# A change to a kernel

A Trainium2 kernel in raw Bass. Each change is traced through the code before it is run; then its result is given, and at the end why.

## The inputs

From the reference program:

~~~python
D_MODEL = 1024
BATCH = 1
SEQ = 512
DEPTH = 2
N_MIXERS = 2
N_POOL_LAYERS = (DEPTH + N_MIXERS - 1) // N_MIXERS
N_MLA_LAYERS = DEPTH // N_MIXERS
EXPAND = 2
POOL_WIDTH = EXPAND * D_MODEL
POOL_WINDOWS = (2, 4, 8, 16)
N_POOL_GROUPS = len(POOL_WINDOWS)
POOL_GROUP = POOL_WIDTH // N_POOL_GROUPS
N_HEADS = 16
QK_NOPE_DIM = 128
QK_ROPE_DIM = 64
QK_HEAD_DIM = QK_NOPE_DIM + QK_ROPE_DIM
V_HEAD_DIM = 128
Q_LORA_RANK = 384
KV_LORA_RANK = 256
MLA_WIDTH = N_HEADS * V_HEAD_DIM
MLA_IN_WIDTH = Q_LORA_RANK + KV_LORA_RANK + QK_ROPE_DIM + MLA_WIDTH
ROPE_THETA = 10000.0
Q_BLOCK = 128
EPS = 1e-6
DEPTH_2 = 1
ATT_PATTERNS = ((128, 1), (512, 4), (2048, 16))
ATT_GROUPS = len(ATT_PATTERNS)
ATT_HEADS = 8
ATT_HEAD_DIM = 64
ATT_WIDTH = ATT_HEADS * ATT_HEAD_DIM
ATT_BLOCK = 128
RWKV_WIDTH = D_MODEL
RWKV_HEAD_DIM = 64
RWKV_HEADS = RWKV_WIDTH // RWKV_HEAD_DIM
DECAY_LORA = 64
AAA_LORA = 64
GATE_LORA = 160
D_FF = 2816
CONV_WIDTH = 3
N_BRANCHES = 2
RMS_EPS = 1e-6
def setup_inputs(seed=0):
    out = dict(first_inputs(seed))
    for name, value in second_inputs(seed + 1).items():
        if name != "x":
            out[name + "_2"] = value
    return out
def setup_inputs(seed=0):
    import zlib
    import numpy as np
    out = dict(_drawn_inputs(seed))
    spreads = {}
    factors = {'pool_norm': 3.812,
     'pool_scale': 6.007,
     'mla_norm': 8.0,
     'mla_q_norm': 8.0,
     'mla_kv_norm': 8.0,
     'b_ada_2': 2.833,
     'norm1_w_2': 6.232,
     'b_gate_2': 8.0,
     'w2_2': 173.986,
     'a0_2': 8.0,
     'k_k_2': 200.0,
     'k_a_2': 8.0,
     'lnx_w_2': 200.0,
     'lnx_b_2': 200.0,
     'norm2_w_2': 29.568,
     'conv_b_2': 64.0,
     'w0_2': 7.651,
     'w_att_out_2': 2.76}
    for name, (base, spread) in spreads.items():
        noise = np.random.default_rng([zlib.crc32(name.encode()), seed]).standard_normal(out[name].shape)
        drawn = base * np.exp(spread * noise) if base else spread * noise
        out[name] = __import__('jax').numpy.asarray(drawn.astype(out[name].dtype))
    for name, factor in factors.items():
        out[name] = (out[name] * factor).astype(out[name].dtype)
    return out
~~~

## The kernel

This version passes the check below. Parts that the changes do not touch are left out, as marked.

~~~python
from contextlib import ExitStack, nullcontext
import numpy as np
import concourse.bass as bass
from concourse import mybir
P = 128
S = 512
D = 1024
DT = D // P
EPS = 1e-6
POOL_WINDOWS = (2, 4, 8, 16)
PAD = 16
HEADS = 16
# ... lines 13 to 18 left out
ATT_HEADS, ATT_DIM = 8, 64
# ... lines 20 to 28 left out
DOWN_K = (8, 8, 6)
# ... lines 30 to 40 left out
AX = mybir.AxisListType
ds = bass.ds
# ... lines 43 to 48 left out
for _name, _rows in VEC_ROWS:
# ... lines 50 to 55 left out
STRIP0 = {}
for _name, _n, _m in STREAM:
    STRIP0[_name] = sum(n * m for _, n, m in STREAM[:len(STRIP0)])
FILLS = {"pool": (12,) * 4, "pool_out": (2,) * 4, "lat": (2, 1, 2, 1), "mz": (4,) * 4, "heads": (16,) * 4,
         "mla_out": (2,) * 4, "att": (9,) * 4, "lora": (1, 0, 1, 1), "rkv": (8, 8, 8, 0), "mix": (8,) * 4,
         "wo": (2,) * 4, "up": (11,) * 4, "down": (2,) * 4}
FILL0 = {}
for _name, _n, _m in STREAM:
    FILL0[_name] = tuple(sum(FILLS[p][b] for p, _, _ in STREAM[:len(FILL0)]) for b in range(4))
ADA_W = 128
# ... lines 66 to 77 stand in the diff
        return (i * 2 + (before + 1)) * 16
    if j % 2 == 0 and STRIP0[ph] > STRIP0["rkv"]:
        before += PAIRS
    return (i * (m // 2) + before) * 16
# ... lines 82 to 123 left out
def build(nc, a, out):
    with ExitStack() as ctx:
# ... lines 126 to 128 left out
        def sem(name):
            if name not in sems:
                sems[name] = ctx.enter_context(nc.semaphore(name))
            return sems[name]
        bank = [ctx.enter_context(nc.psum_tensor(f"bank{b}", [P, S], F32)) for b in range(8)]
        scratch = nc.dram_tensor("stat_scratch", [4, S * ATT_HEADS], F32, kind="Internal").ap()
        raw = [sb(f"raw{b}", [P, 2048]) for b in range(2)]
        whi = [sb(f"whi{b}", [P, 2048], F32R) for b in range(2)]
        wlo = [sb(f"wlo{b}", [P, 2048], F32R) for b in range(2)]
        xT = sb("xT", [P, DT * S])
        hbuf = sb("hbuf", [P, 2 * DT * S], F32R)
        sq = sb("sq", [P, 2 * S])
        hf = sb("hf", [P, 2 * S])
        inv = sb("inv", [P, S])
        vec = sb("vec", [P, VEC_ALL])
        ident = sb("ident", [P, P])
        ones = sb("ones", [P, P])
# ... lines 146 to 156 left out
        ada, gain1, gain2 = cinv[:, 0:48], cinv[:, 48:56], cinv[:, 56:64]
        spare = sb("spare", [P, 1])
        eps_c = sb("eps_c", [P, 1])
# ... lines 160 to 163 left out
        def tile(buf, i):
            return buf[:, i * S:(i + 1) * S]
        def dtile(buf, i):
            return buf[:, ds(i * S, S)]
        def col(name, i):
            return vec[:, VEC0[name] + i:VEC0[name] + i + 1]
# ... lines 170 to 209 left out
        with ExitStack() as st:
# ... lines 211 to 225 left out
            with ExitStack() as st2:
                yr = sb("yr", [P, PAIRS * S], F32, st2)
                with ExitStack() as st3:
# ... lines 229 to 262 left out
                    IW = [tile(sq, h) for h in range(2)]
                    IU = [tile(hf, h) for h in range(2)]
# ... lines 265 to 279 left out
        V, A, G, M = nc.vector, nc.scalar, nc.gpsimd, nc.tensor
        products_done, raw_split = sem("products_done"), sem("raw_split")
        raw_loaded = [sem(f"raw_loaded{b}") for b in range(2)]
        evac = [sem(f"bank_taken{b}") for b in range(4)]
# ... lines 284 to 287 left out
        def out_tile_taken(ph, t):
            b = (t // 2 % 2) * 2 + t % 2
            return evac[b], fill(ph, b) + t // 4 + 1
# ... lines 291 to 367 left out
                    sp.wait_ge(sem("norm.lo"), NORM0["n_kv"]["lo"] + 2)
# ... lines 369 to 403 left out
        def _(pool):
# ... lines 405 to 443 left out
            for ph, n, m in STREAM:
                with phase_loop(pool, n) as i:
                    for j in range(m):
                        s = STRIP0[ph] + i * m + j
                        par = j % 2
                        _, K, W = strip_source(ph, i, j)
                        pool.wait_ge(raw_loaded[par], loaded_value(ph, i, j, m))
                        pool.wait_ge(products_done, done_value(s, 1) - 4)
# ... lines 452 to 454 left out
                        if ph == "heads" and j == 0:
# ... lines 456 to 463 left out
                            for r_, h_, l_ in parts:
                                last = G.tensor_tensor(l_, r_, f32(h_), ALU.subtract)
                            last.then_inc(raw_split, 1)
# ... lines 467 to 469 left out
                        G.tensor_tensor(l, r, f32(h), ALU.subtract).then_inc(raw_split, 1)
                    if ph == "heads":
                        for q in range(ADA_N):
                            if q == 0:
                                pool.wait_ge(sem("ada.col"), i + 1)
                            pool.wait_ge(sem("ada.c"), i * ADA_N + q + 1)
                            take_wait()
                            buf = adaw[q % 3]
                            for half in (4 * ADA_W, 2 * ADA_W, ADA_W):
                                pool.drain()
                                to = buf[:, 0:half] if half > ADA_W else adaacc[:, q * ADA_W:(q + 1) * ADA_W]
# ... lines 481 to 535 stand in the diff
        lat_out = [(tile(latH, d), tile(latL, d)) for d in range(5)]
# ... lines 537 to 549 stand in the diff
                    if half_at is not None and k + 1 == half_at:
                        mm.then_inc(products_done, 1)
                return mm
            def strip_ready(s):
                pe.wait_ge(raw_split, split_value(s))
            def bank_free(ph, b, n):
                if isinstance(n, int) and fill(ph, b) + n == 0:
                    return
# ... lines 558 to 568 stand in the diff
                    for nn in range(2):
                        for half in range(2):
                            strip_ready(STRIP0[ph] + i * 4 + nn * 2 + half)
                            for j in range(2):
                                b = nn * 2 + j
                                if half == 0:
                                    bank_free(ph, b, i)
                                product(bank[b][:, :], half, 256, j * P, P, acts[half * 8:half * 8 + 8],
                                        first=(half == 0), last=(half == 1)).then_inc(products_done, 1)
            pe.wait_ge(sem("consts"), 1)
            pe.wait_ge(sem("x_loaded"), 16)
            for d in range(DT):
                if d >= 2:
                    pe.wait_ge(sem("xt.taken"), d - 1)
# ... lines 583 to 585 left out
                mm.then_inc(sem("xt.t"), 1)
# ... lines 587 to 592 left out
            for g in range(4):
                s0 = STRIP0["pool"] + g * 6
                for j in range(4):
                    two_tiles("pool", s0 + j, j % 2, 3 * g + j // 2, h_out,
                              ready=(sem("norm.lo"), NORM0["n_pool"]["lo"] + 1) if g == 0 and j == 0 else None)
                for j in range(2):
                    two_tiles("pool", s0 + 4 + j, j, 3 * g + 2, pool_acts,
                              ready=(sem("pool.lo"), 4 * g + 1) if j == 0 else None)
            out_product("pool_out", [(tile(y1H, k), tile(y1L, k)) for k in range(16)], sem("pool.ylo"))
            pe_norm(pe, "n_mla", DT)
            for j in range(4):
                s, par, w = STRIP0["lat"] + j, j % 2, LAT[j][1]
                ready = (sem("norm.lo"), NORM0["n_mla"]["lo"] + 1) if j == 0 else None
# ... lines 606 to 618 left out
            pe.wait_ge(sem("norm.lo"), NORM0["n_q"]["lo"] + 3)
            pe.wait_ge(sem("norm.lo"), NORM0["n_kv"]["lo"] + 2)
# ... lines 621 to 623 left out
            with pe.Fori(0, 8) as i:
# ... lines 625 to 659 left out
                def scores(u):
# ... lines 661 to 664 left out
                    dst = score_bank[u % 3]
# ... lines 666 to 700 left out
                pe.wait_ge(sem("ada.acc"), i * ADA_N + (ADA_N + 3))
                bank_free("heads", 3, i * 2 + 1)
                for t in range(6):
                    mm = M.matmul(bank[3][:, t:t + 1], adaacc[:, t * P:(t + 1) * P], ones[:, 0:1],
                                  start=True, stop=True)
# ... lines 706 to 713 stand in the diff
                for kind in range(2):
                    for j in range(2):
                        two_tiles("att", sg + kind * 2 + j, j, 3 * g + kind, h_out,
                                  ready=(sem("norm.lo"), NORM0["n_1"]["lo"] + 1) if g == 0 and kind == 0 and j == 0 else None)
                for j in range(2):
                    strip_ready(sg + 4 + j)
                    for hv in range(2):
                        b = j * 2 + hv
                        bank_free("att", b, 3 * g + 2)
                        for t in range(2):
                            blk = hv * 2 + t
                            dst = bank[b][:, t * 256:(t + 1) * 256]
                            for k in range(DT):
# ... lines 727 to 730 left out
                                wh, wl = whi[j][:, k * 256:(k + 1) * 256], wlo[j][:, k * 256:(k + 1) * 256]
# ... lines 732 to 734 left out
                        mm.then_inc(products_done, 1)
# ... lines 736 to 739 left out
                def scores(u):
                    h, blocks = units[u]
                    U = units_before + u
                    if U >= 2:
                        pe.wait_ge(sem("att.exp"), U - 1)
                    dst, rows = bank[4 + U % 2], slice((h % 2) * 64, (h % 2) * 64 + 64)
                    for qb, kb0, nk, c0 in att_rows(blocks):
                        w = nk * P
                        mask = neg_dil[:, :] if g == 2 else neg_band[:, (2 - nk) * P:2 * P]
                        base = (h // 2) * S
# ... lines 750 to 753 left out
                def turned(u):
                    U = units_before + u
# ... lines 756 to 762 left out
                def values(u):
                    h, blocks = units[u]
                    U = units_before + u
# ... lines 766 to 863 left out
                tiles = {"D": IN4, "N4": IN4, "Z": IN4, "DA": IA4, "A4": IA4, "N2": IA8, "A8": IA8,
                         "A2": IE, "E": IE, "U": IU, "W": IW}
# ... lines 866 to 910 left out
            def solution(p, c):
# ... lines 912 to 916 left out
                mm.then_inc(sem("sq.sa"), 1)
            def state_result(p, par, c):
                cs = slice(c * P, (c + 1) * P)
                pe.wait_ge(sem("sq.se"), p * 4 + c + 1)
                if c < 3:
                    M.matmul(bank[6][:, 0:64], bN[par][:, cs], sapad[:, 0:64], start=True, stop=True,
                             skip_group_check=True)
                    M.matmul(bank[6][:, 64:P], bN[par][:, cs], sapad[:, 192:256], start=False, stop=True,
                             skip_group_check=True)
                    for h in range(2):
                        mm = M.matmul(bank[6][:, h * 64:h * 64 + 64], kN[par][:, cs],
                                      vpad[par][:, c * 256 + h * 192:c * 256 + h * 192 + 64],
                                      start=False, stop=True, skip_group_check=True)
                    if c > 0:
                        mm = M.matmul(bank[6][:, 0:P], ident[:, :], state[:, :], start=False, stop=True,
                                      skip_group_check=True)
                    mm.then_inc(sem("sq.s"), 1)
                for h in range(2):
                    mm = M.matmul(bank[7][:, cs], sapad[:, h * P:(h + 1) * P], Gqb[h][:, cs], start=False,
                                  stop=True, skip_group_check=True)
                if c == 3:
                    mm.then_inc(sem("sq.y"), 1)
            def gate(p):
# ... lines 940 to 949 left out
                M.matmul(bank[5][:, :], same[64][:, :], kN[par][:, :], start=True, stop=True).then_inc(sem("gn.v"), 1)
            def pair(p, par, follows, more):
                grams(p, par, follows)
# ... lines 953 to 961 stand in the diff
                solution(p, 1)
                state_result(p, par, 1)
                right_side(p, par, 2)
# ... lines 965 to 967 left out
                state_result(p, par, 2)
# ... lines 969 to 996 left out
            with pe.Fori(0, 4) as i:
# ... lines 998 to 1000 left out
                pe.wait_ge(sem("mx.lo"), 12)
# ... lines 1002 to 1006 left out
                    two_tiles("wo", STRIP0["wo"] + i * 2 + j, j, i, mix_acts)
            pe_norm(pe, "n_2", DT)
            with pe.Fori(0, 11) as i:
                for j in range(2):
                    two_tiles("up", STRIP0["up"] + i * 2 + j, j, i, h_out,
                              ready=(sem("norm.lo"), NORM0["n_2"]["lo"] + 1) if j == 0 else None)
            pe.wait_ge(sem("up.lo"), FT)
            with pe.Fori(0, 2) as i:
                for nn in range(2):
                    for kk_ in range(3):
                        j6 = nn * 3 + kk_
                        k0 = sum(DOWN_K[:kk_])
                        acts = [(tile(fH, k), tile(fL, k)) for k in range(k0, k0 + DOWN_K[kk_])]
                        strip_ready(STRIP0["down"] + i * 6 + j6)
                        for j in range(2):
                            b = nn * 2 + j
                            if kk_ == 0:
                                bank_free("down", b, i)
# ... lines 1025 to 1036 stand in the diff
        @block.scalar
        def _(act):
            act.wait_ge(sem("vecrow_zero"), 1)
            for row, n, w, src in vec_dmas:
                c0 = row // P * P
                act.dma_start(vecrow[row % P:row % P + n, c0:c0 + w], src).then_inc(sem("vec_loaded"), 16)
            for d in range(DT):
                act.wait_ge(sem("xt.t"), d + 1)
                A.copy(xt[d], bank[5 + d % 2][:, :]).then_inc(sem("xt.taken"), 1)
            def product_ready(s, half):
                act.wait_ge(products_done, done_value(s, half))
            act.drain()
            act_norm(act, "n_pool", xt, D, lambda e, d: e.wait_ge(sem("xt.taken"), d + 1), h_out)
            for g in range(4):
                s0 = STRIP0["pool"] + 6 * g
                for t in range(4):
# ... lines 1053 to 1056 left out
                    A.copy(upad[n % 2][:, PAD:PAD + S], bank[t][:, :]).then_inc(evac[t], 1)
# ... lines 1058 to 1062 left out
            act_norm(act, "n_mla", xt, D, lambda e, d: e.wait_ge(*out_tile_taken("pool_out", d)), h_out)
            act.wait_ge(sem("norm.lo"), NORM0["n_mla"]["lo"] + DT)
# ... lines 1065 to 1067 left out
            for t, (s, half, b) in enumerate(((0, 0, 0), (0, 1, 1), (1, 0, 2), (1, 1, 3), (2, 1, 0))):
                product_ready(s0 + s, half)
                A.copy(lat_t[t], bank[b][:, :]).then_inc(evac[b], 1)
            act.wait_ge(sem("trig.r"), 1)
            A.activation(sinT[:, :], tile(ang, 0), ACT.Sin).then_inc(sem("trig.s"), 1)
            A.activation(tile(ang, 1), tile(ang, 0), ACT.Sin, scale=0.5).then_inc(sem("trig.s"), 1)
# ... lines 1074 to 1083 left out
            act.wait_ge(sem("norm.lo"), NORM0["n_kv"]["lo"] + 2)
            act.wait_ge(sem("krope"), 1)
            score_bank, turn_bank = (bank[4], bank[5], bank[0]), (bank[6], bank[1])
            with act.Fori(0, 8) as i:
                sq_ = STRIP0["heads"] + i * 2
                product_ready(sq_, 0)
                for h in range(2):
                    A.copy(tile(qT, h), bank[h][:, :]).then_inc(evac[h], 1)
                product_ready(sq_ + 1, 0)
                for h, b in ((0, 3), (1, 0)):
                    A.activation(tile(kT, h), bank[b][:, :], ACT.Copy, scale=QK_SCALE).then_inc(evac[b], 1)
                product_ready(sq_ + 1, 1)
                for b in (1, 2):
                    A.copy(vN[:, (b - 1) * 512:b * 512], bank[b][:, :]).then_inc(evac[b], 1)
# ... lines 1098 to 1110 left out
                def upper_part(h):
                    act.wait_ge(sem("m.y"), i * 2 + h + 1)
                    A.copy(dtile(y2H, i * 2 + h), dtile(zm, i * 2 + h)).then_inc(sem("m.hi"), 1)
# ... lines 1114 to 1117 left out
                        exponentials(u + 2)
                    take_turned(u)
                    if u == 6:
                        upper_part(0)
# ... lines 1122 to 1129 stand in the diff
                sg = STRIP0["att"] + g * 6
                for kind, dst in ((0, aq), (1, ak)):
                    for t in range(4):
                        product_ready(sg + kind * 2 + t // 2, t % 2)
                        o, x = tile(dst, t), bank[t][:, :]
                        if g:
                            o, x = o.rearrange("p (b q) -> p b q", b=4), x.rearrange("p (q b) -> p b q", b=4)
                        A.activation(o, x, ACT.Copy, scale=ATT_DIM ** -0.5 if kind == 0 else 1.0)\
# ... lines 1138 to 1141 left out
                for j in range(2):
                    for hv in range(2):
# ... lines 1144 to 1146 left out
                        for par in range(2):
                            cp = A.copy(av6[:, 2 * hv:2 * hv + 2, 2 * j:2 * j + 2, par, par, :], x[:, :, :, par, :])
                        cp.then_inc(evac[b], 1)
                units = att_units(g)
                def take_pair(u):
                    h = units[u][0]
                    act.wait_ge(sem("att.pv"), units_before + u + 1)
                    A.copy(tile(num[g], h // 2), bank[7][:, :]).then_inc(sem("att.num"), 1)
                def pair_ends(u):
                    return units[u][0] % 2 == 1 and (u + 1 == len(units) or units[u + 1][0] != units[u][0])
                for u in range(len(units) + 2):
                    if u < len(units):
                        h, blocks = units[u]
                        U = units_before + u
# ... lines 1161 to 1263 left out
            def pair(p, par, more):
# ... lines 1265 to 1289 left out
                act.wait_ge(sem("sq.y"), p + 1)
                A.activation(aT[par][:, :], bank[7][:, :], ACT.Copy, scale=SCAN_SCALE ** -2).then_inc(sem("gn.y"), 1)
# ... lines 1292 to 1294 left out
                A.activation(kN[par][:, :], rT[par][:, :], ACT.Square).then_inc(sem("gn.q"), 1)
# ... lines 1296 to 1314 left out
            act.wait_ge(sem("norm.lo"), NORM0["n_1"]["lo"] + DT)
            for k in range(12):
                src, dst = (tile(at, k), tile(atH, k)) if k < 4 else (tile(yr, k - 4), tile(rH, k - 4))
                A.copy(dst, src).then_inc(sem("mx.hi"), 1)
            with act.Fori(0, 4) as i:
                s0 = STRIP0["mix"] + i * 4
                for j, buf in enumerate((sq, hf)):
                    for half in range(2):
                        act.wait_ge(sem("mx.lo2"), i * 2 + 1)
# ... lines 1324 to 1330 stand in the diff
                s0 = STRIP0["up"] + i * 2
                for t in range(4):
                    act.wait_ge(sem("up.conv"), i * 4 + t + 1)
                    product_ready(s0 + t // 2, t % 2)
                    A.copy(cpad[t % 2][:, 2:2 + S], bank[t][:, :]).then_inc(evac[t], 1)
# ... lines 1336 to 1342 stand in the diff
                if t >= 2:
                    act.wait_ge(sem(f"out_stored{t % 2}"), 16)
                A.copy(yout[t % 2][:, half * S:(half + 1) * S], bank[4 + q % 2][:, :]).then_inc(sem("fin.out"), 1)
        @block.vector
        def _(dve):
            def product_ready(s, half):
                dve.wait_ge(products_done, done_value(s, half))
            def split(hi, lo, x):
                V.tensor_copy(hi, x)
# ... lines 1352 to 1372 left out
            V.tensor_scalar(neg_dil[:, :], tmp_mask[:, :], BIG, -BIG, ALU.mult, ALU.add).then_inc(sem("masks"), 1)
            dve.wait_ge(sem("vec.t"), 1)
            V.tensor_copy(vec[:, :], bank[4][:, 0:VEC_ALL]).then_inc(sem("vec.ready"), 1)
# ... lines 1376 to 1383 left out
            for g, w in enumerate(POOL_WINDOWS):
                s0 = STRIP0["pool"] + 6 * g
                for t in range(4):
# ... lines 1387 to 1401 left out
                    if g >= 1 and t == 0:
                        product_ready(s0 - 1, 1)
                    split(tile(poolH, t), tile(poolL, t), mean).then_inc(sem("pool.lo"), 1)
                    dve.drain()
                for t in range(4):
                    product_ready(s0 + 4 + t // 2, t % 2)
                    dve.wait_ge(evac[t], 3 * g + 2)
                    y = tmp[t % 2][:, 0:S]
                    V.scalar_tensor_tensor(y, bank[t][:, :], col("pool_scale", 4 * g + t), tile(zp, t),
                                           ALU.mult, ALU.mult).then_inc(evac[t], 1)
# ... lines 1412 to 1427 stand in the diff
            dve.drain()
            V.tensor_scalar(a0_, a0_, invf[:, 0:1], None, ALU.mult)
            dve.drain()
            V.tensor_scalar(a1_, a0_, 1.0 / (2.0 * np.pi), ROUND, ALU.mult, ALU.add)
            dve.drain()
            V.tensor_scalar(a1_, a1_, ROUND, None, ALU.subtract)
            for part in TWO_PI:
                dve.drain()
                V.scalar_tensor_tensor(a0_, a1_, -part, a0_, ALU.mult, ALU.add)
# ... lines 1437 to 1445 left out
            def rotate(x, t, turned, rows):
                V.tensor_tensor(t, x[0:rows, :], cosT[0:rows, :], ALU.mult)
                for q in range(0, rows, 32):
                    o = q ^ 32
                    last = V.tensor_tensor(turned[q:q + 32, :], x[o:o + 32, :], sinT[q:q + 32, :], ALU.mult)
# ... lines 1451 to 1464 left out
            with dve.Fori(0, 8) as i:
# ... lines 1466 to 1474 left out
                rotate(bank[2], tile(sq, 0), tile(sq, 1), P).then_inc(evac[2], 1)
                dve.drain()
                V.tensor_tensor(qrope[:, :], tile(sq, 0), tile(sq, 1), ALU.add).then_inc(sem("qrope"), 1)
# ... lines 1478 to 1493 left out
                def lower_part(h):
                    dve.wait_ge(sem("m.hi"), i * 2 + h + 1)
                    V.tensor_tensor(dtile(y2L, i * 2 + h), dtile(zm, i * 2 + h), f32(dtile(y2H, i * 2 + h)),
                                    ALU.subtract).then_inc(sem("m.lo"), 1)
# ... lines 1498 to 1506 left out
                        gated(0)
                lower_part(0)
                gated(1)
# ... lines 1510 to 1516 stand in the diff
            for gain, name, c0 in ((gain1, "norm1_w_2", DT), (gain2, "norm2_w_2", 4 * DT)):
# ... lines 1518 to 1527 stand in the diff
            for g in range(3):
                units = att_units(g)
                def maxima(u):
                    h, blocks = units[u]
                    U = units_before + u
# ... lines 1533 to 1535 left out
                    for run in runs:
                        qb, _, nk, c0 = run[0]
# ... lines 1538 to 1540 left out
                        last = V.tensor_reduce(nmax[:, m0:m0 + (n - 1) * ATT_HEADS + 1:ATT_HEADS], x, AX.X, ALU.max,
                                               negate=True)
                    last.then_inc(sem("att.max"), 1)
                def take_turned(u):
                    U = units_before + u
# ... lines 1546 to 1564 left out
            for g in range(3):
                last = V.tensor_tensor(facs[g], zden[:, :], negs[g], ALU.subtract)
# ... lines 1567 to 1577 left out
            for g in range(3):
                last = V.tensor_tensor(facs[g], facs[g], zden[:, :], ALU.mult)
# ... lines 1580 to 1682 left out
            def pair(p, par, follows, more):
# ... lines 1684 to 1702 left out
                for k, step in enumerate(INVERSE):
                    for h in range(2):
                        waited = False
                        for which, (_, _, by, to, part) in enumerate(step["mm"]):
# ... lines 1707 to 1713 left out
                            if to == "A2":
                                last = V.tensor_copy(IE[h][:, :], x)
                            else:
                                dst = columns(IU[h] if to == "+U" else IW[h], part)
                                last = V.tensor_tensor(dst, x, dst, ALU.add)
# ... lines 1719 to 1743 left out
            for k in range(12):
                src, hi, lo = (tile(at, k), tile(atH, k), tile(atL, k)) if k < 4 else \
                    (tile(yr, k - 4), tile(rH, k - 4), tile(rL, k - 4))
                dve.wait_ge(sem("mx.hi"), k + 1)
                V.tensor_tensor(lo, src, f32(hi), ALU.subtract).then_inc(sem("mx.lo"), 1)
            dve.drain()
            with dve.Fori(0, 4) as i:
                s0 = STRIP0["mix"] + i * 4
                for half in range(2):
                    dve.wait_ge(evac[half], fill("mix", half) + i * 2 + 1)
                    product_ready(s0 + 2, half)
                    V.tensor_tensor(tile(sq, half), bank[half][:, :], tile(sq, half), ALU.mult).then_inc(evac[half], 1)
                for half in range(2):
                    b = 2 + half
                    dve.wait_ge(evac[b], fill("mix", b) + i * 2 + 1)
                    product_ready(s0 + 3, half)
                    V.tensor_tensor(tile(hf, half), bank[b][:, :], tile(hf, half), ALU.mult).then_inc(evac[b], 1)
                    dve.drain()
                    V.tensor_tensor(tile(sq, half), tile(sq, half), tile(hf, half), ALU.add)
# ... lines 1763 to 1778 stand in the diff
            dve.drain()
            cw, cb = VEC0["conv_w_2"], VEC0["conv_b_2"]
            with dve.Fori(0, 11) as i:
                for t in range(4):
                    n = i * 2 + (FT if t >= 2 else 0) + t % 2
                    u, acc = cpad[t % 2], tile(sq if t < 2 else hf, t % 2)
                    wt = [vec[:, ds(n + (cw + 2 * FT * j), 1)] for j in range(3)]
# ... lines 1786 to 1790 left out
                    V.scalar_tensor_tensor(acc, u[:, 2:S + 2], wt[2], acc, ALU.mult, ALU.add)\
                        .then_inc(sem("up.conv"), 1)
                    if t >= 2:
                        j = t - 2
                        dve.drain()
                        dve.wait_ge(sem("up.silu"), i * 2 + j + 1)
                        V.tensor_tensor(acc, acc, tile(sq, j), ALU.mult)
# ... lines 1798 to 1812 stand in the diff
        "r_k_2", "lnx_w_2", "lnx_b_2", "w_att_out_2", "w_rwkv_out_2", "w_o_2", "norm2_w_2", "w_up_2", "conv_w_2",
        "conv_b_2", "w_down_2", "norm_f_w_2"]
def kernel(**inputs):
# ... lines 1816 to 1829 left out
~~~

## The check

Each version is built for the chip and then run in the instruction-level simulator with its race detector on. The run must end, and the outputs must be finite and agree with the reference within bounds. A version can fail by a data race, a semaphore race, a deadlock, NaN or inf, wrong values, a read of memory that it has not written, or a refusal by the build. The simulator fills memory that was never written with NaN and refuses most reads of bytes that still belong to an earlier tile.

## Change 1, to the kernel above

~~~diff
--- before.py
+++ after.py
@@ -66,12 +66,11 @@
 ADA_N = 6 * D // 8 // ADA_W
 RAW_CREDIT = 2
 SPLIT_CREDIT = 4
-NORMS = [("n_pool", DT, True), ("n_mla", DT, True), ("n_q", 3, True), ("n_kv", 2, True), ("n_fin", DT, False),
-         ("n_1", DT, True), ("n_2", DT, True), ("n_out", DT, False)]
-NORM0 = {}
-for _k, (_name, _, _) in enumerate(NORMS):
-    _all, _split = sum(n for _, n, _ in NORMS[:_k]), sum(n for _, n, o in NORMS[:_k] if o)
-    NORM0[_name] = {"sq": _all, "sum": _all, "hf": _all, "rms": _k, "hi": _split, "lo": _split}
+NORM_COUNTS = ("sq", "sum", "rms", "hf", "lo")
+NORMS = [("n_pool", DT, 1, 1, DT, DT), ("n_mla", DT, 1, 1, DT, DT), ("n_q", 3, 1, 1, 3, 3), ("n_kv", 2, 1, 1, 2, 2),
+         ("n_fin", 2 * DT, 2, 1, 0, 0), ("n_1", 0, 0, 1, DT, DT), ("n_2", DT, 1, 1, DT, DT), ("n_out", DT, 1, 1, DT, 0)]
+NORM0 = {row[0]: {c: sum(r[1 + n] for r in NORMS[:k]) for n, c in enumerate(NORM_COUNTS)}
+         for k, row in enumerate(NORMS)}
 def loaded_value(ph, i, j, m):
     before = STRIP0[ph] // 2 + j // 2 + 1
     if ph == "rkv" and j == 0:
@@ -481,55 +480,69 @@
                                 add = G.tensor_tensor(to, buf[:, 0:half], buf[:, half:2 * half], ALU.add)
                             add.then_inc(sem("ada.acc"), 1)
                             pool.drain()
-        def act_norm(act, name, srcs, width, src_ready, outs):
-            n = len(srcs)
-            for d in range(n):
+        def act_squares(act, name, srcs, src_ready, gains=None):
+            each = 2 if gains else 1
+            for d, x in enumerate(srcs):
                 src_ready(act, d)
-                if d >= 2:
-                    act.wait_ge(sem("norm.sum"), NORM0[name]["sum"] + d - 1)
-                A.activation(tile(sq, d % 2), srcs[d], ACT.Square).then_inc(sem("norm.sq"), 1)
-            act.wait_ge(sem("norm.sum"), NORM0[name]["sum"] + n)
-            A.activation(inv[:, :], bank[7][:, :], ACT.Sqrt, scale=1.0 / width, bias=eps_c[:, 0:1])\
-                .then_inc(sem("norm.rms"), 1)
-            if outs:
-                for d in range(n):
-                    act.wait_ge(sem("norm.hf"), NORM0[name]["hf"] + d + 1)
-                    A.copy(outs[d][0], tile(hf, d % 2)).then_inc(sem("norm.hi"), 1)
+                base = NORM0[name]["sq"] + each * d
+                for n in range(each):
+                    b = n if gains else d % 2
+                    if d >= (1 if gains else 2):
+                        act.wait_ge(sem("norm.acc"), base + n - 1)
+                    A.activation(tile(sq, b), x, ACT.Square, scale=gains[d] if n else 1.0)\
+                        .then_inc(sem("norm.sq"), 1)
+        def act_rms(act, name, width, out_, src):
+            act.wait_ge(sem("norm.sum"), NORM0[name]["sum"] + 1)
+            A.activation(out_, src, ACT.Sqrt, scale=1.0 / width, bias=eps_c[:, 0:1]).then_inc(sem("norm.rms"), 1)
+        def act_upper(act, name, outs, shifts=None):
+            for d, (hi, _) in enumerate(outs):
+                act.wait_ge(sem("norm.hf"), NORM0[name]["hf"] + d + 1)
+                if shifts is None:
+                    cp = A.copy(hi, tile(hf, d % 2))
+                else:
+                    cp = A.activation(hi, tile(hf, d % 2), ACT.Identity, bias=shifts[d])
+                cp.then_inc(sem("norm.hi"), 1)
+        def act_norm(act, name, srcs, width, src_ready, outs, shifts=None):
+            act_squares(act, name, srcs, src_ready)
+            act_rms(act, name, width, inv[:, :], bank[7][:, :])
+            act_upper(act, name, outs, shifts)
         def pe_norm(pe, name, n):
-            for d in range(n):
-                pe.wait_ge(sem("norm.sq"), NORM0[name]["sq"] + d + 1)
-                M.matmul(bank[7][:, :], ones[:, :], tile(sq, d % 2), start=(d == 0), stop=(d == n - 1))\
-                    .then_inc(sem("norm.sum"), 1)
-        def dve_norm(dve, name, srcs, gains, outs, shifts=None):
-            n = len(srcs)
+            pe.wait_ge(sem("norm.acc"), NORM0[name]["sq"] + n)
+            M.matmul(bank[7][:, :], ones[:, :], inv[:, :], start=True, stop=True).then_inc(sem("norm.sum"), 1)
+        def add_squares(dve, name, d, which=None):
+            dve.wait_ge(sem("norm.sq"), NORM0[name]["sq"] + (d if which is None else 2 * d + which) + 1)
+            acc, x = (tile(hf, 0) if which else inv[:, :]), tile(sq, d % 2 if which is None else which)
+            dve.drain()
+            add = V.tensor_tensor(acc, acc, x, ALU.add) if d else V.tensor_copy(acc, x)
+            add.then_inc(sem("norm.acc"), 1)
+        def dve_inverse(dve, name):
             dve.wait_ge(sem("norm.rms"), NORM0[name]["rms"] + 1)
             V.reciprocal(inv[:, :], inv[:, :])
             dve.drain()
-            if not outs:
-                for d in range(n):
-                    V.scalar_tensor_tensor(srcs[d], srcs[d], gains[d], inv[:, :], ALU.mult, ALU.mult)\
-                        .then_inc(sem("norm.hf"), 1)
-                return
+        def dve_split(dve, name, srcs, gains, outs, shifts=None):
+            n = len(srcs)
             def normed(d):
                 if d >= 2:
-                    dve.wait_ge(sem("norm.hi"), NORM0[name]["hi"] + d - 1)
-                if shifts is None:
-                    V.scalar_tensor_tensor(tile(hf, d % 2), srcs[d], gains[d], inv[:, :], ALU.mult, ALU.mult)\
-                        .then_inc(sem("norm.hf"), 1)
-                else:
-                    V.scalar_tensor_tensor(tile(hf, d % 2), srcs[d], gains[d], inv[:, :], ALU.mult, ALU.mult)
-                    dve.drain()
-                    V.tensor_scalar(tile(hf, d % 2), tile(hf, d % 2), shifts[d], None, ALU.add)\
-                        .then_inc(sem("norm.hf"), 1)
+                    dve.wait_ge(sem("norm.hi"), NORM0[name]["lo"] + d - 1)
+                V.scalar_tensor_tensor(tile(hf, d % 2), srcs[d], gains[d], inv[:, :], ALU.mult, ALU.mult)\
+                    .then_inc(sem("norm.hf"), 1)
             normed(0)
             for d in range(n):
                 if d + 1 < n:
                     normed(d + 1)
                 dve.drain()
-                dve.wait_ge(sem("norm.hi"), NORM0[name]["hi"] + d + 1)
-                V.tensor_tensor(outs[d][1], tile(hf, d % 2), f32(outs[d][0]), ALU.subtract)\
-                    .then_inc(sem("norm.lo"), 1)
-                dve.drain()
+                dve.wait_ge(sem("norm.hi"), NORM0[name]["lo"] + d + 1)
+                x, (hi, lo) = tile(hf, d % 2), outs[d]
+                low = V.tensor_tensor(lo, x, f32(hi), ALU.subtract) if shifts is None else \
+                    V.scalar_tensor_tensor(lo, x, shifts[d], f32(hi), ALU.add, ALU.subtract)
+                low.then_inc(sem("norm.lo"), 1)
+                dve.drain()
+        def dve_norm(dve, name, srcs, gains, outs, shifts=None, added=False):
+            if not added:
+                for d in range(len(srcs)):
+                    add_squares(dve, name, d)
+            dve_inverse(dve, name)
+            dve_split(dve, name, srcs, gains, outs, shifts)
         xt = [tile(xT, d) for d in range(DT)]
         h_out = [(hH[d], hL[d]) for d in range(DT)]
         lat_t = [tile(lat, d) for d in range(5)]
@@ -537,13 +550,11 @@
         cols = lambda name, n: [col(name, d) for d in range(n)]
         @block.tensor
         def _(pe):
-            def product(dst, slot, W, c0, cw, acts, first=True, last=True, ready=None, half_at=None):
+            def product(dst, slot, W, c0, cw, acts, first=True, last=True, half_at=None):
                 n = len(acts)
                 for k in range(n):
                     wh = whi[slot][:, k * W + c0:k * W + c0 + cw]
                     wl = wlo[slot][:, k * W + c0:k * W + c0 + cw]
-                    if ready is not None:
-                        pe.wait_ge(ready[0], ready[1] + k)
                     M.matmul(dst, wh, acts[k][0], start=(first and k == 0), stop=False)
                     M.matmul(dst, wh, acts[k][1], start=False, stop=False)
                     mm = M.matmul(dst, wl, acts[k][0], start=False, stop=(last and k == n - 1))
@@ -558,11 +569,24 @@
                 pe.wait_ge(evac[b], fill(ph, b) + n)
             def two_tiles(ph, s, par, n, acts, ready=None):
                 strip_ready(s)
+                if ready is not None:
+                    for j in range(2):
+                        bank_free(ph, par * 2 + j, n)
+                    for k in range(len(acts)):
+                        pe.wait_ge(ready[0], ready[1] + k)
+                        for j in range(2):
+                            dst, c0 = bank[par * 2 + j][:, :], k * 256 + j * P
+                            wh, wl = whi[par][:, c0:c0 + P], wlo[par][:, c0:c0 + P]
+                            M.matmul(dst, wh, acts[k][0], start=(k == 0), stop=False)
+                            M.matmul(dst, wh, acts[k][1], start=False, stop=False)
+                            mm = M.matmul(dst, wl, acts[k][0], start=False, stop=(k == len(acts) - 1))
+                            if k == len(acts) - 1:
+                                mm.then_inc(products_done, 1)
+                    return
                 for j in range(2):
                     b = par * 2 + j
                     bank_free(ph, b, n)
-                    product(bank[b][:, :], par, 256, j * P, P, acts, ready=ready if j == 0 else None)\
-                        .then_inc(products_done, 1)
+                    product(bank[b][:, :], par, 256, j * P, P, acts).then_inc(products_done, 1)
             def out_product(ph, acts, ready):
                 pe.wait_ge(ready, 16)
                 with pe.Fori(0, 2) as i:
@@ -706,8 +730,8 @@
                 mm.then_inc(sem("ada.col"), 1)
                 values(1)
             out_product("mla_out", [(y2H[:, k * S:(k + 1) * S], tile(y2L, k)) for k in range(16)], sem("m.lo"))
-            pe_norm(pe, "n_fin", DT)
-            pe_norm(pe, "n_1", DT)
+            pe_norm(pe, "n_fin", 2 * DT)
+            M.matmul(bank[6][:, :], ones[:, :], tile(hf, 0), start=True, stop=True).then_inc(sem("norm.sum"), 1)
             units_before = 0
             for g in range(3):
                 sg = STRIP0["att"] + g * 6
@@ -953,9 +977,9 @@
                 inverse(p, more)
                 right_side(p, par, 0)
                 solution(p, 0)
+                state_result(p, par, 0)
                 if more:
                     lora_products(p + 1)
-                state_result(p, par, 0)
                 right_side(p, par, 1)
                 if more:
                     key_norms(p + 1)
@@ -1025,12 +1049,13 @@
                             product(bank[b][:, :], j6 % 2, 256, j * P, P, acts, first=(kk_ == 0),
                                     last=(kk_ == 2)).then_inc(products_done, 1)
             pe_norm(pe, "n_out", DT)
-            pe.wait_ge(sem("norm.hf"), NORM0["n_out"]["hf"] + DT)
             for q in range(8):
                 t, half = q // 2, q % 2
                 if q >= 2:
                     pe.wait_ge(sem("fin.out"), q - 1)
                 for d in range(4):
+                    if q < 2:
+                        pe.wait_ge(sem("norm.hf"), NORM0["n_out"]["hf"] + half * 4 + d + 1)
                     mm = M.transpose(bank[4 + q % 2][:, d * P:(d + 1) * P],
                                      xT[:, (half * 4 + d) * S + t * P:(half * 4 + d) * S + (t + 1) * P], ident[:, :])
                 mm.then_inc(sem("fin.t"), 1)
@@ -1122,8 +1147,12 @@
                 act.wait_ge(sem("ada.col"), i + 2)
                 A.copy(ada[:, ds(i * 6, 6)], bank[3][:, 0:6]).then_inc(evac[3], 1)
                 upper_part(1)
-            act_norm(act, "n_fin", xt, D, lambda e, d: e.wait_ge(*out_tile_taken("mla_out", d)), None)
-            act_norm(act, "n_1", xt, D, lambda e, d: e.wait_ge(sem("norm.hf"), NORM0["n_fin"]["hf"] + d + 1), h_out)
+            act_squares(act, "n_fin", xt, lambda e, d: e.wait_ge(*out_tile_taken("mla_out", d)),
+                        cols("final_norm", DT))
+            act_rms(act, "n_fin", D, inv[:, :], bank[7][:, :])
+            act.wait_ge(sem("fin.ms"), 1)
+            act_rms(act, "n_1", D, tile(hf, 0), tile(hf, 1))
+            act_upper(act, "n_1", h_out, [ada[:, d:d + 1] for d in range(DT)])
             act.wait_ge(sem("norm.lo"), NORM0["n_1"]["lo"] + DT)
             units_before = 0
             for g in range(3):
@@ -1324,7 +1353,8 @@
                         product_ready(s0 + j, half)
                         A.activation(tile(buf, half), bank[2 * j + half][:, :], ACT.Sigmoid,
                                      bias=dcol("b_gate_2", i * 2 + (j * DT + half))).then_inc(evac[2 * j + half], 1)
-            act_norm(act, "n_2", xt, D, lambda e, d: e.wait_ge(*out_tile_taken("wo", d)), h_out)
+            act_norm(act, "n_2", xt, D, lambda e, d: e.wait_ge(*out_tile_taken("wo", d)), h_out,
+                     [ada[:, 3 * DT + d:3 * DT + d + 1] for d in range(DT)])
             act.wait_ge(sem("norm.lo"), NORM0["n_2"]["lo"] + DT)
             act.wait_ge(sem("up.zero"), 1)
             with act.Fori(0, 11) as i:
@@ -1336,7 +1366,7 @@
                     if t >= 2:
                         act.wait_ge(sem("up.conv"), i * 4 + t + 1)
                         A.activation(tile(sq, t - 2), tile(sq, t - 2), ACT.Silu).then_inc(sem("up.silu"), 1)
-            act_norm(act, "n_out", xt, D, lambda e, d: e.wait_ge(*out_tile_taken("down", d)), None)
+            act_norm(act, "n_out", xt, D, lambda e, d: e.wait_ge(*out_tile_taken("down", d)), [])
             for q in range(8):
                 t, half = q // 2, q % 2
                 act.wait_ge(sem("fin.t"), q + 1)
@@ -1412,16 +1442,20 @@
                     dve.drain()
                     split(tile(y1H, 4 * g + t), tile(y1L, 4 * g + t), y).then_inc(sem("pool.ylo"), 1)
                     dve.drain()
-            def residual(ph):
-                with dve.Fori(0, 2) as i:
-                    for nn in range(2):
-                        for j in range(2):
-                            product_ready(STRIP0[ph] + i * 4 + nn * 2 + 1, j)
-                            x = dtile(xT, i * 4 + nn * 2 + j)
-                            V.tensor_tensor(x, bank[nn * 2 + j][:, :], x, ALU.add).then_inc(evac[nn * 2 + j], 1)
-            residual("pool_out")
-            dve.drain()
-            dve_norm(dve, "n_mla", xt, cols("mla_norm", DT), h_out)
+            def residual(ph, strips, last, name, gate=None, squares=(None,)):
+                for t in range(DT):
+                    product_ready(STRIP0[ph] + t // 4 * 2 * strips + t // 2 % 2 * strips + last, t % 2)
+                    b = t // 2 % 2 * 2 + t % 2
+                    add = V.tensor_tensor(xt[t], bank[b][:, :], xt[t], ALU.add) if gate is None else \
+                        V.scalar_tensor_tensor(xt[t], bank[b][:, :], ada[:, gate + t:gate + t + 1], xt[t],
+                                               ALU.mult, ALU.add)
+                    add.then_inc(evac[b], 1)
+                    for d in [t - 1] * (t > 0) + [t] * (t == DT - 1):
+                        for which in squares:
+                            add_squares(dve, name, d, which)
+            residual("pool_out", 2, 1, "n_mla")
+            dve.drain()
+            dve_norm(dve, "n_mla", xt, cols("mla_norm", DT), h_out, added=True)
             dve.wait_ge(sem("pos_loaded"), 32)
             a0_, a1_, a2_ = [tile(ang, n) for n in range(3)]
             V.tensor_copy(a0_, posi[:, :])
@@ -1510,7 +1544,6 @@
                 dve.drain()
                 lower_part(1)
             dve.drain()
-            residual("mla_out")
             dve.wait_ge(evac[3], fill("heads", 3) + 16)
             V.tensor_tensor(ada[:, :], ada[:, :], vec[:, VEC0["b_ada_2"]:VEC0["b_ada_2"] + 48], ALU.add)
             dve.drain()
@@ -1518,10 +1551,20 @@
                 V.scalar_tensor_tensor(gain[:, :], ada[:, c0:c0 + DT], 1.0, vec[:, VEC0[name]:VEC0[name] + DT],
                                        ALU.add, ALU.mult)
             dve.drain()
-            dve_norm(dve, "n_fin", xt, cols("final_norm", DT), None)
-            dve.drain()
-            dve_norm(dve, "n_1", xt, [gain1[:, d:d + 1] for d in range(DT)], h_out,
-                     [ada[:, d:d + 1] for d in range(DT)])
+            residual("mla_out", 2, 1, "n_fin", squares=(0, 1))
+            dve_inverse(dve, "n_fin")
+            dve.wait_ge(sem("norm.sum"), NORM0["n_fin"]["sum"] + 2)
+            V.tensor_tensor(tile(hf, 1), bank[6][:, :], inv[:, :], ALU.mult)
+            dve.drain()
+            V.tensor_tensor(tile(hf, 1), tile(hf, 1), inv[:, :], ALU.mult).then_inc(sem("fin.ms"), 1)
+            for d in range(DT):
+                V.scalar_tensor_tensor(xt[d], xt[d], col("final_norm", d), inv[:, :], ALU.mult, ALU.mult)
+            dve.wait_ge(sem("norm.rms"), NORM0["n_1"]["rms"] + 1)
+            dve.drain()
+            V.reciprocal(inv[:, :], tile(hf, 0))
+            dve.drain()
+            dve_split(dve, "n_1", xt, [gain1[:, d:d + 1] for d in range(DT)], h_out,
+                      [ada[:, d:d + 1] for d in range(DT)])
             dve.drain()
             V.memset(av[:, :], 0.0).then_inc(sem("att.vz"), 1)
             units_before = 0
@@ -1763,16 +1806,10 @@
                     dve.drain()
                     split(dtile(mixH, i * 2 + half), dtile(mixL, i * 2 + half), tile(sq, half))\
                         .then_inc(sem("mx.lo2"), 1)
-            with dve.Fori(0, 2) as i:
-                for j in range(2):
-                    for half in range(2):
-                        product_ready(STRIP0["wo"] + i * 2 + j, half)
-                        b, t = j * 2 + half, i * 4 + (j * 2 + half)
-                        V.scalar_tensor_tensor(dtile(xT, t), bank[b][:, :], ada[:, ds(t + 2 * DT, 1)], dtile(xT, t),
-                                               ALU.mult, ALU.add).then_inc(evac[b], 1)
+            residual("wo", 1, 0, "n_2", 2 * DT)
             dve.drain()
             dve_norm(dve, "n_2", xt, [gain2[:, d:d + 1] for d in range(DT)], h_out,
-                     [ada[:, 3 * DT + d:3 * DT + d + 1] for d in range(DT)])
+                     [ada[:, 3 * DT + d:3 * DT + d + 1] for d in range(DT)], added=True)
             for b in range(2):
                 last = V.memset(cpad[b][:, 0:2], 0.0)
             last.then_inc(sem("up.zero"), 1)
@@ -1798,15 +1835,11 @@
                         dve.drain()
                         split(dtile(fH, i * 2 + j), dtile(fL, i * 2 + j), acc).then_inc(sem("up.lo"), 1)
                 dve.drain()
-            with dve.Fori(0, 2) as i:
-                for nn in range(2):
-                    for half in range(2):
-                        product_ready(STRIP0["down"] + i * 6 + nn * 3 + 2, half)
-                        b, t = nn * 2 + half, i * 4 + (nn * 2 + half)
-                        V.scalar_tensor_tensor(dtile(xT, t), bank[b][:, :], ada[:, ds(t + 5 * DT, 1)], dtile(xT, t),
-                                               ALU.mult, ALU.add).then_inc(evac[b], 1)
-            dve.drain()
-            dve_norm(dve, "n_out", xt, cols("norm_f_w_2", DT), None)
+            residual("down", 3, 2, "n_out", 5 * DT)
+            dve_inverse(dve, "n_out")
+            for d in range(DT):
+                V.scalar_tensor_tensor(xt[d], xt[d], col("norm_f_w_2", d), inv[:, :], ALU.mult, ALU.mult)\
+                    .then_inc(sem("norm.hf"), 1)
 _INS = ["x", "positions", "pool_norm", "pool_w_in", "pool_w_group", "pool_scale", "pool_w_out", "mla_norm", "mla_w_in",
         "mla_q_norm", "mla_w_q_b", "mla_kv_norm", "mla_w_kv_b", "mla_w_out", "final_norm", "c_2", "w_ada_2", "b_ada_2",
         "norm1_w_2", "w_in_2", "b_gate_2", "mu_shift_2", "w0_2", "w2_2", "a0_2", "a2_2", "g2_2", "k_k_2", "k_a_2",
~~~

### Trace

1. The diff, in order:
   - `NORMS`/`NORM0`: per-norm counts become explicit, in columns sq, sum, rms, hf, lo.
   - Norm helpers: squares are now added on the vector engine into `inv` (and `tile(hf, 0)`) with a new semaphore `norm.acc`. One ones-matmul per sum goes to `bank[7]`. Shifts are folded into the ACT upper copy and the lower subtraction.
   - `product` loses `ready`. `two_tiles` interleaves two banks over k when `ready` is given.
   - PE at n_fin/n_1: `pe_norm("n_fin", 16)`, then a matmul of `tile(hf, 0)` to `bank[6]`.
   - PE `pair`: `state_result(p, par, 0)` moves before `lora_products(p + 1)`.
   - PE n_out: per-tile `norm.hf` waits.
   - ACT n_fin/n_1: squares twice, two `act_rms` calls, `act_upper`; n_2 gets shifts; n_out gets `[]`.
   - DVE: `residual` is unrolled and adds squares one tile late. n_fin/n_1 are fused through `fin.ms`. wo and down use `residual`.

2. Bases from `sum(r[1 + n] for r in NORMS[:k])`. Column sum is r[2]: n_pool 1, n_mla 1, n_q 1, n_kv 1, n_fin 2, n_1 0, n_2 1, n_out 1. Bases for sum: 0, 1, 2, 3, 4, 6, 6, 7. Bases for sq: 0, 8, 16, 19, 21, 37, 37, 45. Bases for rms: 0 to 7. Column hf is 8, 8, 3, 2, 0, 8, 8, 8, so its bases are 0, 8, 16, 19, 21, 21, 29, 37. Column lo has bases 0, 8, 16, 19, 21, 21, 29, 37.

3. Can ACT overwrite a square before it is added? For n_mla, d = 0 and 1 write `tile(sq, 0)` and `tile(sq, 1)` without an acc wait. d = 2 waits `norm.acc` >= 8 + 1 = 9, which is the add of d = 0. d = 7 waits 8 + 6 = 14, the add of d = 5, same half. For n_fin, index m = 2d + n waits 21 + m - 1, the add of m - 2: d = 1, n = 0 waits 22; d = 7, n = 1 waits 21 + 14 = 35. The half is protected in every trip. Across norms, `act_rms` waits for the sum, which follows the last acc. Closed by `act.wait_ge(sem("norm.acc"), base + n - 1)`.

   In the one-square form base is `sq + d` and n is 0, so the value is sq + d - 1, as used above.

4. Does residual with the late adds stall? At t = 1 DVE raises `evac` for tile 1 and then waits for square 0, which ACT can make once evac of tile 0 arrived. In the one-square form, at t = 2 it waits for square 1; ACT needs only evac 1. ACT's square 2 needs evac 2 and acc of square 0, made in t = 1. At t = 7 the list is `[6] + [7]`, so both remaining squares are added after the evac increment. The two engines advance together.

   The strip index also agrees. For pool_out t = 5 gives 1*4 + 0 + 1, half 1; the old loop had i = 1, nn = 0, j = 1, strip 4 + 1. For down t = 7: 6 + 3 + 2 = 11, equal to i = 1, nn = 1. For wo t = 6: 2 + 1 = 3, half 0, equal to i = 1, j = 1.

5. Accumulator hazards: `add_squares` drains before every add, so the read-modify-write of `inv` follows the earlier one. The Trainium skill (VectorE) warns that the pipeline flush alone does not protect a same-engine read after write; the explicit `dve.drain()` stands in each place. The PE reads `inv` after `norm.acc` >= base + n, and ACT writes `inv` only after `norm.sum`. Ordered.

6. `two_tiles` with `ready`: both banks freed first, then k runs over `acts` with j inside. Each bank has its own `start=(k == 0)`; the groups lie in different banks, so the clearing described in the skill's PSUM page does not cross. The two `products_done` increments come in order j = 0, 1, as before. Nothing is wrong there.

7. The norm sums up to n_fin, by count. `pe_norm` raises `norm.sum` once. After n_pool, n_mla, n_q and n_kv the value is 4 (the q and kv calls lie in left-out lines, but their ACT waits of base + 1 = 3 and 4 demand the same count). `pe_norm(pe, "n_fin", 2 * DT)` waits acc >= 21 + 16 = 37 and raises it to 5. The next line, the matmul to `bank[6]`, raises it to 6.

   ACT `act_rms(act, "n_fin", ...)` waits 4 + 1 = 5: met. DVE waits `NORM0["n_fin"]["sum"] + 2` = 6: met. DVE forms `tile(hf, 1)` and raises `fin.ms` to 1. ACT passes `act.wait_ge(sem("fin.ms"), 1)`.

8. The next ACT line is `act_rms(act, "n_1", D, tile(hf, 0), tile(hf, 1))`. Its first line is `act.wait_ge(sem("norm.sum"), NORM0[name]["sum"] + 1)`. Is that value already reached, since n_1 has no sum of its own? The base is 6, so the wait is for 7, while only 6 increments have been made. The row `("n_1", 0, 0, 1, DT, DT)` states that n_1 makes none.

9. Who can make the seventh? In printed code the next is `pe_norm(pe, "n_2", DT)`, placed on PE after the attention, recurrence and wo parts. Before it PE runs `two_tiles("att", ..., ready=(norm.lo, 21 + 1))`, whose first trip needs `norm.lo` >= 22. That increment comes from `dve_split("n_1")`. DVE, after scaling the eight tiles, stands at `dve.wait_ge(sem("norm.rms"), NORM0["n_1"]["rms"] + 1)` = 6. `norm.rms` is 5 until ACT issues the very activation behind the wait for 7. The cycle is ACT -> PE(n_2) -> DVE(n_1) -> ACT. `pe_norm("n_2")` also needs acc 45 from squares issued later on ACT.

   Could a left-out line raise `norm.sum` once more? Lines between n_fin and the att loop on PE are all printed, and an extra earlier increment would make the DVE wait for 6 and the ACT wait for 5 pass too early. The printed counts give no such increment.

10. Remaining places, briefly. The shift algebra holds: upper = round(hf + shift), lower = (hf + shift) - upper. n_out transposes at q = 0 and q = 1 wait hf 37 + 1 up to 37 + 8, covering all eight tiles. The move of `state_result` depends on `lora_products` and the ACT/DVE `pair` bodies, which are left out; it lies after the stop.

11. Ranking: the wait in step 8 is unreachable on every schedule, and nothing before it was found to race or to read unwritten bytes. The forecast is a deadlock at the n_1 root on ACT, with PE and DVE held behind it.

Verdict before the run: it deadlocks (chance of passing: 3 in 100).

### Result

The version deadlocked.

~~~text
DeadlockException: Deadlock detected!
simulate(): machine quiescent with 51 timeline(s) still parked — deadlock:
  core 0 I-10339: parked on SemWait { wait: SyncWait { sync_type: semaphore, id: 196, ant_name: Some("norm.rms"), wait_mode: sem_ge_imm, wait_value: Some(6), wait_reg: None }, receive_overhead_ns: 11 }
  core 0 I-11856: parked on SemWait { wait: SyncWait { sync_type: semaphore, id: 101, ant_name: Some("raw_split"), wait_mode: sem_ge_reg, wait_value: None, wait_reg: Some("SP_tmp_314") }, receive_overhead_ns: 0 }
  core 0 I-3458: parked on SemWait { wait: SyncWait { sync_type: semaphore, id: 109, ant_name: Some("norm.lo"), wait_mode: sem_ge_imm, wait_value: Some(22), wait_reg: None }, receive_overhead_ns: 29 }
~~~

## Trying a fix

Steps 8 and 9 found it: DVE's parked `norm.rms` wait for 6 and PE's `norm.lo` wait for 22 follow from ACT's `norm.sum` wait for 7. The second sum must count under `n_1`, whose base becomes 5 and wait 6. The printed message is cut.

~~~diff
--- before.py
+++ after.py
@@ -69,5 +69,5 @@
 NORM_COUNTS = ("sq", "sum", "rms", "hf", "lo")
 NORMS = [("n_pool", DT, 1, 1, DT, DT), ("n_mla", DT, 1, 1, DT, DT), ("n_q", 3, 1, 1, 3, 3), ("n_kv", 2, 1, 1, 2, 2),
-         ("n_fin", 2 * DT, 2, 1, 0, 0), ("n_1", 0, 0, 1, DT, DT), ("n_2", DT, 1, 1, DT, DT), ("n_out", DT, 1, 1, DT, 0)]
+         ("n_fin", 2 * DT, 1, 1, 0, 0), ("n_1", 0, 1, 1, DT, DT), ("n_2", DT, 1, 1, DT, DT), ("n_out", DT, 1, 1, DT, 0)]
 NORM0 = {row[0]: {c: sum(r[1 + n] for r in NORMS[:k]) for n, c in enumerate(NORM_COUNTS)}
          for k, row in enumerate(NORMS)}
~~~

The sum bases become 4 for `n_fin`, 5 for `n_1`, 6 for `n_2` and 7 for `n_out`; only that of `n_1` moves. ACT then waits for 6, which the `bank[6]` matmul supplies before `fin.ms`. DVE's wait for 6 is unchanged. The remaining risk lies in code the stop hid, chiefly `state_result(p, par, 0)` ahead of `lora_products(p + 1)`, whose partners on ACT and DVE are left out. A pass is likely. Chance of passing: 77 in 100.

The patched version passed the check.

The pass confirms that the moved count lets n_1 through and that no printed check fails behind it, with the moved `state_result` included; the patched version was not run on a chip. The patch cures the fault by making the table agree with the order in which the two sums are used. ACT's wait is kept, though `fin.ms` already implies it. Nothing of the change is given up, and the check calls for no other mending.

## Why change 1 failed

A count wait can pass only if enough increments can come before anything that the wait itself holds back; the code's counts and the order of its waits decide this. Before the change, n_1 made its own eight `norm.sum` increments through `pe_norm(pe, "n_1", DT)`, and its last wait, for its base plus eight, counted these. A chip would hang too (not run): the Trainium skill's page on debugging hangs names unsatisfiable semaphore waits as a cause.

The trace in hindsight. The forecast was right. Steps 7 to 9 decided it and hold, and the message prints the two waits that step 9 derived. Step 7 took the n_q and n_kv sums from left-out lines, inferring them from waits whose values follow from the table but whose calls are left out as well. It did not say that the tensor engine's n_pool call is also left out. The runs fit the inferred count of 4. Step 10 left the moved `state_result(p, par, 0)` open, since the scalar and vector `pair` bodies are partly left out. The patched version keeps that move and passes this check; that settles nothing about a chip.

To carry over. When a change alters the counts from which a wait takes its value, or the instructions that make the increments, recount the semaphore at each such wait and ask which instruction makes the last increment and what it waits for itself.
